# A change to a kernel

A Trainium2 kernel in raw Bass. Each change is traced through the code before it is run; then its result is given, and at the end why.

## The inputs

From the reference program:

~~~python
D_MODEL = 1024
BATCH = 1
SEQ = 1024
DEPTH = 2
N_MIXERS = 3
D_FF = 4 * D_MODEL
NORM_EPS = 1e-6
ROPE_THETA = 10000.0
OUT_SCALE = 0.5
RET_HEADS = 4
RET_DK = D_MODEL // RET_HEADS
RET_DV = 2 * RET_DK
RET_QK = RET_HEADS * RET_DK
RET_V = RET_HEADS * RET_DV
RET_CHUNK = 128
SWA_HEADS = 16
SWA_KV_HEADS = 4
SWA_HEAD_DIM = D_MODEL // SWA_HEADS
SWA_GROUP = SWA_HEADS // SWA_KV_HEADS
SWA_WINDOW = 128
GDN_QK_HEADS = 8
GDN_V_HEADS = 16
GDN_HEAD_DIM = 128
GDN_QK = GDN_QK_HEADS * GDN_HEAD_DIM
GDN_V = GDN_V_HEADS * GDN_HEAD_DIM
GDN_CONV_DIM = 2 * GDN_QK + GDN_V
GDN_CONV = 4
GDN_CHUNK = 64
N_RET = (DEPTH + N_MIXERS - 1) // N_MIXERS
N_SWA = (DEPTH + N_MIXERS - 2) // N_MIXERS
N_GDN = (DEPTH + N_MIXERS - 3) // N_MIXERS
kernel_name = "hybrid_retention_swa_gdn_trunk"
~~~

The reference program's inputs, by name, type and shape:

~~~text
x: float32 [1, 1024, 1024]
positions: int32 [1, 1024]
norm_mix: float32 [2, 1024]
norm_mlp: float32 [2, 1024]
w_up: float32 [2, 1024, 4096]
w_down: float32 [2, 4096, 1024]
ret_w_in: float32 [1, 1024, 6144]
ret_w_out: float32 [1, 2048, 1024]
swa_w_in: float32 [1, 1024, 1536]
swa_q_gain: float32 [1, 64]
swa_k_gain: float32 [1, 64]
swa_sinks: float32 [1, 16]
swa_w_out: float32 [1, 1024, 1024]
gdn_w_in: float32 [0, 1024, 6176]
gdn_conv_w: float32 [0, 4, 4096]
gdn_a_log: float32 [0, 16]
gdn_dt_bias: float32 [0, 16]
gdn_out_gain: float32 [0, 128]
gdn_w_out: float32 [0, 2048, 1024]
~~~

## The kernel

This version passes the check below. Parts that the changes do not touch are left out, as marked.

~~~python
import math
from contextlib import ExitStack
import concourse.bass as bass
from concourse import mybir
F32 = mybir.dt.float32
F32R = mybir.dt.float32r
I32 = mybir.dt.int32
ALU = mybir.AluOpType
ACT = mybir.ActivationFunctionType
AX = mybir.AxisListType
P = 128
D = 1024
# ... lines 13 to 27 left out
SW_DH = 64
SW_GQ = (SW_HEADS // SW_KV) * SW_DH
SW_COLS = SW_GQ + 2 * SW_DH
SW_NH = SW_GQ // SW_DH + 1
# ... lines 32 to 62 left out
U_BANK = {1: 4, 6: 4, 7: 4, 2: 0, 5: 2, 3: 2, 4: 6}
# ... lines 64 to 93 left out
def trunk(nc, x_in, positions, norm_mix, norm_mlp, w_up, w_down, ret_in, ret_out, sw_in, q_gain,
          k_gain, sinks, sw_out, c_ident, c_causal, c_mask, c_head, c_freq, c_freq_row, out, y_dram, x_dram, a_dram, t_dram, r_dram):
    ctx = ExitStack()
    with ctx:
        def sb(name, shape, dt=F32, stack=ctx):
            return stack.enter_context(nc.sbuf_tensor(name, shape, dt))
        def sem(name):
            return ctx.enter_context(nc.semaphore(name))
        ident = sb("ident", [P, P])
# ... lines 103 to 167 left out
            gvar = sb("gvar", [P, 1], F32, z)
            grs = sb("grs", [P, 1], F32, z)
            gtmp = sb("gtmp", [P, 1], F32, z)
            gscale = sb("gscale", [P, 1], F32, z)
            gbias = sb("gbias", [P, 1], F32, z)
        with place(146) as z:
            wqg_hi = sb("wqg_hi", [P, 4, PIECE], F32R, z)
            wqg_lo = sb("wqg_lo", [P, 4, PIECE], F32R, z)
        yn, y, yT, rope_u = xn[:, 0, 0:DV], xn[:, 0, DV:D], xn[:, 1, 0:DV], xn[:, 1, DV:D]
        posf = kq[0:1, 0, :]
        pos_i = kq[0:1, 1, :].bitcast(I32)
        work_t, turns, turnc, ang = kq[:, 0, :], kq[:, 1, :], kq[:, 2, :], kq[:, 3, :]
        aT_hi, aT_lo, wd_hi, wd_lo = [], [], [], []
        for b, (ka, kw) in enumerate(((146, 162), (112, 128), (0, 64))):
            with place(ka) as z:
                aT_hi.append(sb(f"aT_hi{b}", [P, 2, S], F32R, z))
                aT_lo.append(sb(f"aT_lo{b}", [P, 2, S], F32R, z))
            with place(kw) as z:
                wd_hi.append(sb(f"wd_hi{b}", [P, 2, D], F32R, z))
                wd_lo.append(sb(f"wd_lo{b}", [P, 2, D], F32R, z))
        op_hi, op_lo = {}, {}
        for i in range(2):
            with place(32 * i) as z:
                for side in "AB":
                    op_hi[side, i] = sb(f"op{side}_hi{i}", [P, 4, HALF], F32R, z)
                    op_lo[side, i] = sb(f"op{side}_lo{i}", [P, 4, HALF], F32R, z)
        blk, rblk = {}, {}
        for kb, names in ((64, ("B0", "B1")), (112, ("B2", "B3", "AV")), (146, ("A11", "A12", "A21", "A22"))):
            with place(kb) as z:
                for name in names:
                    blk[name] = sb(f"blk{name}", [P, 4, HALF], F32, z)
        for kb, names in ((64, ("A11", "B11")), (112, ("B12", "B22", "AV", "BV")), (146, ("A12", "B21", "A21", "A22"))):
            with place(kb) as z:
                for name in names:
                    rblk[name] = sb(f"rblk{name}", [P, 4, HALF], F32, z)
        with place(146) as z:
            uw_hi = sb("uw_hi", [P, URING, 4 * P], F32R, z)
            uw_lo = sb("uw_lo", [P, URING, 4 * P], F32R, z)
            us1 = sb("us1", [P, 2, 4, P], F32, z)
        with place(112) as z:
            h12 = sb("h12", [P, 4, HALF], F32, z)
            upost = sb("upost", [P, 4, HALF], F32, z)
            us2 = sb("us2", [P, 2, 4, P], F32, z)
            work_s = sb("work_s", [P, TT, 32], F32, z)
            ut1 = sb("ut1", [P, 4, HALF], F32, z)
# ... lines 213 to 222 stand in the diff
            sins = sb("sins", [P, TT, 32], F32, z)
        with place(32) as z:
            squares = sb("squares", [P, 2, HALF], F32, z)
# ... lines 226 to 232 stand in the diff
            qk_raw = sb("qk_raw", [P, SW_NH, SW_DH], F32, z)
            sink_b = sb("sink_b", [P, SW_HEADS], F32, z)
            hss = sb("hss", [P, SW_NH], F32, z)
            hvar = sb("hvar", [P, SW_NH], F32, z)
            hrs = sb("hrs", [P, SW_NH], F32, z)
            htmp = sb("htmp", [P, SW_NH], F32, z)
            hconst = sb("hconst", [P, 3, SW_NH], F32, z)
            smax = sb("smax", [P, 4], F32, z)
            nmax = sb("nmax", [P, 4], F32, z)
            sdif = sb("sdif", [P, 4], F32, z)
            ssum = sb("ssum", [P, 4], F32, z)
            esink = sb("esink", [P, 4], F32, z)
            den = sb("den", [P, 4], F32, z)
            rden = sb("rden", [P, 4], F32, z)
        prob = xn[:, 0, :].rearrange("p (h s n) -> p h s n", s=2, n=P)
        nqk = SW_NH * SW_DH
        qkn = scr[:, 0:nqk].rearrange("p (a d) -> p a d", d=SW_DH)
        rope_s = scr[:, nqk:2 * nqk].rearrange("p (a d) -> p a d", d=SW_DH)
        qr = scr[:, 2 * nqk:2 * nqk + SW_GQ]
        rb = scr
        ones = scr[:, D - P:D]
        grows = scr[0:4 * KT, 0:P]
        ps = ctx.enter_context(nc.psum_tensor("ps", [P, 8, HALF], F32))
        BD = (0, 1, 2, 3)
        BV, BG, BK, BSC, BO, BST, BY = 0, 1, 2, 3, 4, 5, 7
        SA, SB, SS, SP_, SO = 0, 1, 2, 4, 6
        BDS = (7, 1)
        BSTAT = 6
        BRB = (6, 6)
        raw_in = [sem(f"raw_in{i}") for i in range(RING)]
        id_in = sem("id_in")
        const_in = sem("const_in")
        passed = {"SP": sem("sp_passed"), "DVE": sem("dve_passed")}
        gain_in = sem("gain_in")
        gT_mm = sem("gT_mm")
        gT_s = sem("gT_s")
        ones_s = sem("ones_s")
        pos_in = sem("pos_in")
        freq_in = sem("freq_in")
        x_in_s = [sem(f"x_in{t}") for t in range(TT)]
        x_out_s = [sem(f"x_out_then_in_{name}") for name in ("B0", "B1", "B2", "B3", "A11", "A12")]
        w_hi = sem("w_hi")
        w_lo = sem("w_lo")
        n_tr = sem("n_tr")
        n_x0 = sem("n_x0")
# ... lines 278 to 353 left out
        sw_zero = sem("sw_zero")
# ... lines 355 to 365 left out
        sw_radd = sem("sw_radd")
        b_mm = sem("b_mm")
        sw_qhi = sem("sw_qhi")
        sw_qlo = sem("sw_qlo")
        c_mm = sem("c_mm")
# ... lines 371 to 392 left out
        def split_hi(act, m0, i, per, j, dst, shape=None):
# ... lines 394 to 397 left out
            act.activation(dst, src, ACT.Copy).then_inc(w_hi, 1)
# ... lines 399 to 437 left out
        def product(pe, bank, pairs, begin=True):
            last = None
            for i, (ah, al, bh, bl) in enumerate(pairs):
                pe.matmul(bank, ah, bh, start=(begin and i == 0), stop=False, skip_group_check=not begin)
                pe.matmul(bank, ah, bl, start=False, stop=False, skip_group_check=not begin)
                last = pe.matmul(bank, al, bh, start=False, stop=(i == len(pairs) - 1), skip_group_check=not begin)
            return last
        def tile_of(m):
            return m % KT, slice(m // KT * HALF, (m // KT + 1) * HALF)
# ... lines 447 to 471 left out
        def norm_act(act, m, final):
            k, cols = tile_of(m)
            act.wait_ge(x_add, final + m + 1)
            act.activation(hT_hi[:, k, cols], xT[:, k, cols], ACT.Copy, scale=gain(2, k)).then_inc(n_hi, 1)
# ... lines 476 to 498 left out
        def norm_rstd(dve, n, half, meanwhile=()):
            cols = slice(0, TT) if n % 2 else slice(4 * half, 4 * half + 4)
# ... lines 501 to 513 left out
        def norm_dg(dve, n, half):
            dve.tensor_tensor(dg_of(n, half).rearrange("p (j n) -> p j n", n=P),
                              ident[:].unsqueeze(1).to_broadcast([P, 4, P]),
                              rstd[:, n % 2, 4 * half:4 * half + 4].unsqueeze(2).to_broadcast([P, 4, P]),
# ... lines 518 to 524 left out
        def x_transpose_to(pe, t, k, bank, last):
            ins = pe.transpose(ps[:, bank, (t % 4) * P:(t % 4 + 1) * P], xtok[:, t, k * P:(k + 1) * P], ident[:])
# ... lines 527 to 536 left out
        def first_hi(act, m):
# ... lines 538 to 541 left out
            act.activation(hT_hi[:, k, cols], ps[:, x_bank(m), :], ACT.Copy, scale=gain(0, k)).then_inc(n_hi, 1)
        def x_slot(m):
            return (yn, y, yT, x_early[:, 0, :], x_early[:, 1, :], x_early[:, 2, :])[m % XS]
        def first_copy(act, m):
            wait(act, x_out_s[m % XS], 16 * (m // XS))
            act.wait_ge(n_lo, m + 1)
            act.activation(x_slot(m), ps[:, x_bank(m), :], ACT.Copy).then_inc(n_x0, 1)
# ... lines 549 to 564 left out
        def down(pe, g, m, b=0, banks=BD):
# ... lines 566 to 568 left out
            product(pe, ps[:, banks[m % nb], :],
                    [(wd_hi[b][:, j, k * P:(k + 1) * P], wd_lo[b][:, j, k * P:(k + 1) * P],
                      aT_hi[b][:, j, cols], aT_lo[b][:, j, cols]) for j in range(2)]).then_inc(down_mm, 1)
        def add(dve, g, m, banks=BD):
# ... lines 573 to 682 left out
        def p_hi_act(act, layer, s):
# ... lines 684 to 687 left out
            act.activation(uw(uw_hi, P_SLOT[s]), block_of(j, q), ACT.Copy).then_inc(u_hi, 1)
# ... lines 689 to 693 left out
        def u_hi_act(act, layer, p, s):
# ... lines 695 to 703 left out
            act.activation(uw(uw_hi, s % URING), weight(i, q), ACT.Copy).then_inc(u_hi, 1)
# ... lines 705 to 730 left out
        def u_pe(pe, layer, p):
            g = (PAIRS - 1) * layer + p - 1
            first = isinstance(p, int) and p == 1
            for s in range(OPS):
# ... lines 735 to 750 left out
                product(pe, ps[:, U_BANK[i] + q, :],
                        [(uw_hi[:, s % URING, k * P:(k + 1) * P], uw_lo[:, s % URING, k * P:(k + 1) * P],
                          bh[i][:, k, :], bl[i][:, k, :]) for k in range(4)], begin=i in (1, 2, 4, 5)).then_inc(u_mm, 1)
        def u_copy_act(act, layer, p, i, q):
# ... lines 755 to 763 left out
            act.activation(keep(kind, q), ps[:, U_BANK[1] + q, :], ACT.Copy).then_inc(u_cp, 1)
        def u_add_dve(dve, layer, p, c, q):
# ... lines 766 to 776 left out
            dst, bank = keep(kind_of(p, c), q), ps[:, U_BANK[i] + q, :]
            if c in (11, 21):
                dve.tensor_tensor(dst, bank, keep(source, q), ALU.add).then_inc(u_add, 1)
            else:
                dve.tensor_tensor(dst, keep(source, q), bank, ALU.subtract).then_inc(u_add, 1)
# ... lines 782 to 799 left out
        def p_half(pe, layer, r, b):
# ... lines 801 to 806 left out
            return product(pe, ps[:, P_BANK[layer][r], :],
# ... lines 808 to 855 left out
        def b_hi_act(act, layer, i, kk, final):
            n = 2 * layer + 1
            if i in FROM_X:
                k, src = x_of(i, kk)
                act.wait_ge(x_add, final + 4 * FROM_X.index(i) + kk + 1)
                act.activation(bh[i][:, kk, :], src, ACT.Copy, scale=gain(n, k)).then_inc(nb_hi[i], 1)
            else:
# ... lines 863 to 872 left out
                act.activation(bh[i][:, kk, :], src, ACT.Copy).then_inc(nb_hi[i], 1)
# ... lines 874 to 882 left out
        def h12_act(act, layer, kk, final):
            act.wait_ge(down_mm, final + TILES)
            act.wait_ge(x_add, final + KT + kk + 1)
            act.activation(h12[:, kk, :], xT[:, kk, HALF:S], ACT.Copy, scale=gain(2 * layer + 1, kk)).then_inc(n_h12, 1)
# ... lines 887 to 978 left out
        def rb_sp(sp, layer):
# ... lines 980 to 985 left out
            else:
                sp.wait_ge(b_mm, TT * SW_KV)
# ... lines 988 to 1126 left out
        def piece_of(h):
            return slice(4 // PARTS * h, 4 // PARTS * (h + 1))
# ... lines 1129 to 1164 left out
        def op_hi_act(act, layer, n, h, side):
# ... lines 1166 to 1176 left out
            act.activation(op_hi[side, (n + 1) % 2][:, piece_of(h), :], part(layer, name, h), ACT.Copy).then_inc(op_hi_s, 1)
# ... lines 1178 to 1192 left out
        def op_pe(pe, layer, n):
# ... lines 1194 to 1196 left out
            for m in range(4):
# ... lines 1198 to 1201 left out
                i, c = (n + 1) % 2, slice(m * P, (m + 1) * P)
                product(pe, ps[:, op_bank(n, m), :],
# ... lines 1204 to 1299 left out
        def out_transpose(pe, m):
# ... lines 1301 to 1303 left out
            for j in range(4):
                last = pe.transpose(ps[:, 4 + m % 4, j * P:(j + 1) * P],
                                    xT[:, k, m // KT * HALF + j * P:m // KT * HALF + (j + 1) * P], ident[:])
# ... lines 1307 to 1318 left out
        def out_act_tile(act, m):
            act.wait_ge(n_tr, TILES + m + 1)
            act.activation(out_place(m), ps[:, 4 + m % 4, :].rearrange("p (j n) -> p j n", n=P), ACT.Copy).then_inc(o_ev, 1)
# ... lines 1322 to 1325 left out
        def qk_pair(pe, h, i):
# ... lines 1327 to 1335 left out
            for a in range(2):
# ... lines 1337 to 1340 left out
                last = product(pe, ps[:, 2 * (i % 2) + a, :],
# ... lines 1342 to 1345 left out
        def qk_first(pe, i, meanwhile={}):
            which, half = i % 2, i // 2
            cols = slice(half * HALF, (half + 1) * HALF)
# ... lines 1349 to 1351 left out
            for k in range(KT):
# ... lines 1353 to 1356 left out
                for a in range(2):
# ... lines 1358 to 1360 left out
                    bank = ps[:, 2 * which + a, :]
                    pe.matmul(bank, wh, hT_hi[:, k, cols], start=(k == 0), stop=False)
                    pe.matmul(bank, wh, hT_lo[:, k, cols], start=False, stop=False)
                    last = pe.matmul(bank, wl, hT_hi[:, k, cols], start=False, stop=(k == KT - 1))
# ... lines 1365 to 1367 left out
        def vg_product(pe, n, bank, w_h, w_l):
            return product(pe, ps[:, bank, :],
# ... lines 1370 to 1385 left out
        def y_transpose(pe, h, n):
            pe.wait_ge(y_s, NCH * h + n + 1)
            wait(pe, yT_s, NCH * h + n)
            for j in range(4):
                last = pe.transpose(ps[:, BY, j * P:(j + 1) * P], y[:, j * P:(j + 1) * P], ident[:])
            last.then_inc(yt_mm, 1)
        def scores_pe(pe, h, n):
            k = NCH * h + n
            cols = slice(n * CH, (n + 1) * CH)
# ... lines 1395 to 1400 left out
            for j in range(2):
                last = pe.transpose(ps[:, BK, j * P:(j + 1) * P], kq[:, j, cols], ident[:])
# ... lines 1403 to 1406 left out
        def chunk_pe(pe, h, n):
# ... lines 1408 to 1416 left out
            last = product(pe, ps[:, BO, :], [(sc_hi[:], sc_lo[:], v_hi[:], v_lo[:])])
            if n:
                pe.wait_ge(st_lo_s, (NCH - 1) * h + n)
                last = product(pe, ps[:, BO, :],
                               [(q_hi[:, j, :], q_lo[:, j, :], st_hi[:, j, :], st_lo[:, j, :]) for j in range(2)], begin=False)
            last.then_inc(o_mm, 1)
            if n < NCH - 1:
                pe.wait_ge(k_lo_s, k + 1)
                wait(pe, st_upd, (NCH - 1) * h + n)
                for j in range(2):
                    last = product(pe, ps[:, BST + j, :],
# ... lines 1428 to 1432 left out
        def first_pe(pe):
# ... lines 1434 to 1440 left out
            pe.transpose(ps[:, 5, 0:4 * KT], grows, ident[0:4 * KT, 0:4 * KT]).then_inc(gT_mm, 1)
# ... lines 1442 to 1488 left out
        def v_hi_act(act, h, n):
# ... lines 1490 to 1494 left out
            act.activation(v_hi[:], ps[:, BV, :], ACT.Copy, scale=hv[:, n:n + 1]).then_inc(v_hi_s, 1)
# ... lines 1496 to 1500 left out
        def yT_act(act, h, n):
# ... lines 1502 to 1504 left out
            act.activation(yT, ps[:, BY, :], ACT.Copy).then_inc(yT_s, 1)
# ... lines 1506 to 1509 left out
        def scores_act(act, h, n):
            k = NCH * h + n
            cols = slice(n * CH, (n + 1) * CH)
# ... lines 1513 to 1515 left out
            act.activation(q_hi[:], kq[:, 2:4, cols], ACT.Copy).then_inc(q_hi_s, 1)
            act.wait_ge(kt_mm, k + 1)
            act.activation(k_hi[:], ps[:, BK, 0:DK], ACT.Copy).then_inc(k_hi_s, 1)
            act.wait_ge(sc_masked, k + 1)
            act.activation(sc_hi[:], sc[:], ACT.Copy).then_inc(sc_hi_s, 1)
        def chunk_act(act, h, n, before_end):
# ... lines 1522 to 1531 left out
            if n < NCH - 1:
                act.wait_ge(st_upd, (NCH - 1) * h + n + 1)
                act.activation(st_hi[:], state[:], ACT.Copy, scale=hc[:, 3:4]).then_inc(st_hi_s, 1)
# ... lines 1535 to 1556 left out
        def rope_dve(dve, h, i, first):
# ... lines 1558 to 1561 left out
            cols = slice(half * HALF, (half + 1) * HALF)
# ... lines 1563 to 1574 left out
        def rope_pool(pool, h, i, first):
            half, which = (i // 2, i % 2) if first else (i % 2, i // 2)
            cols = slice(half * HALF, (half + 1) * HALF)
# ... lines 1578 to 1595 left out
        def chunk_dve(dve, h, n, before_end):
            k = NCH * h + n
            cols = slice(n * CH, (n + 1) * CH)
# ... lines 1599 to 1666 left out
        def scale_tables(dve, half):
            dve.wait_ge(n_rb, half + 1)
            cols = slice(half * HALF, (half + 1) * HALF)
            for table_ in (cosr, sinr):
                dve.tensor_tensor(table_[:, cols], ps[:, BRB[half], :], table_[:, cols], ALU.mult).then_inc(tab_r, 1)
        def head_dve(dve, h, last, first=False):
# ... lines 1673 to 1799 left out
        KC = SW_HEADS * SW_DH
        VC = KC + SW_KV * SW_DH
        def sw_sp_in(sp, g):
            for j in range(2):
                load_piece(sp, PC_SW, g, SW_PIECES, j, sw_w[:, :, bass.ds(SW_GQ * g + j * P, P)], P)
            for j in range(2):
# ... lines 1806 to 1809 left out
                dst = raw[:, 2 + j, 0:KT * SW_DH].rearrange("p (k n) -> p k n", n=SW_DH)
                sp.dma_start(dst, sw_w[:, :, bass.ds(c + SW_DH * g, SW_DH)]).then_inc(raw_in[2 + j], 16)
# ... lines 1812 to 1819 left out
        def sw_piece(j):
            if j < 2:
                return (raw[:, j, :].rearrange("p (k n) -> p k n", n=P),
                        ws_hi[:, :, j * P:(j + 1) * P], ws_lo[:, :, j * P:(j + 1) * P])
            if j < 4:
                c = SW_GQ + (j - 2) * SW_DH
                return (raw[:, j, 0:KT * SW_DH].rearrange("p (k n) -> p k n", n=SW_DH),
                        ws_hi[:, :, c:c + SW_DH], ws_lo[:, :, c:c + SW_DH])
            k, c = j % 2, (j - 4) // 2 * HALF
            return raw[:, j - 4, 0:HALF], wd_hi[1][:, k, c:c + HALF], wd_lo[1][:, k, c:c + HALF]
        def sw_split_hi(act, g, j):
            arrived(act, PC_SW, g, SW_PIECES, j)
            src, hi, _ = sw_piece(j)
            act.activation(hi, src, ACT.Copy).then_inc(w_hi, 1)
        def sw_split_lo(dve, g, j):
            dve.wait_ge(w_hi, WC_SW + SW_PIECES * g + j + 1)
            src, hi, lo = sw_piece(j)
            dve.tensor_tensor(lo, src, hi.bitcast(F32), ALU.subtract).then_inc(w_lo, 1)
        def a_pe(pe, g, t):
            i = TT * g + t
            if t == 0:
                pe.wait_ge(w_lo, WC_SW + SW_PIECES * g + 4)
                if isinstance(g, int) and g == 0:
                    pe.wait_ge(x_add, TILES * DG_SW - 3)
            if isinstance(g, int) and g == 0 and t == 4:
                hT_ready(pe, 1)
            wait(pe, sw_vlo, i)
            pairs = [(hT_hi[:, k, t * P:(t + 1) * P], hT_lo[:, k, t * P:(t + 1) * P], ws_hi[:, k, :], ws_lo[:, k, :])
                     for k in range(KT)]
            if isinstance(g, int) and i == 0:
                for k in range(KT):
                    pe.wait_ge(n_lo, TILES + k + 1)
                    last = product(pe, ps[:, SA, 0:SW_COLS], pairs[k:k + 1], begin=k == 0)
                last.then_inc(a_mm, 1)
            else:
                product(pe, ps[:, SA, 0:SW_COLS], pairs).then_inc(a_mm, 1)
        def b_pe(pe, g, t):
            i = TT * g + t
            pe.wait_ge(sw_radd, i + 1)
            wait(pe, sw_qlo, 2 * i)
            if isinstance(g, int) and i == 0:
                pe.wait_ge(x_add, TILES * DG_SW - 2)
            ahead = 2 if t == TT - 1 and not (isinstance(g, int) and g == SW_KV - 1) else 0
            if not isinstance(i, int) or i > 5:
                pe.wait_ge(x_add, TILES * DG_SW + 2 * (i - 5) + ahead)
# ... lines 1865 to 1880 stand in the diff
            for s in range(2):
                wait(pe, sw_plo, 2 * (i - 1) + s + 1)
                if isinstance(g, int) and i == 0:
                    pe.wait_ge(x_add, TILES * DG_SW)
                for hh in range(4):
                    last = pe.transpose(ps[:, SP_ + s, hh * P:(hh + 1) * P], prob[:, hh, s, :], ident[:])
                last.then_inc(d_mm, 1)
        def e_pe(pe, g, t):
            i = TT * g + t
            pe.wait_ge(sw_plo, 2 * (i + 1))
            wait(pe, sw_olo, i)
            if isinstance(g, int) and i == 0:
                pe.wait_ge(n_var, 4)
            pairs = []
            for s in range(2):
                vs = t % 4 if t % 2 == s else (t - 1) % 4
                for odd in range(2):
                    c = slice(2 * SW_DH * vs + SW_DH * (1 - odd), 2 * SW_DH * vs + SW_DH * (3 - odd))
                    pairs.append((vp_hi[:, c], vp_lo[:, c], pT_hi[:, s, odd::2, :], pT_lo[:, s, odd::2, :]))
            product(pe, ps[:, SO, 0:2 * P].rearrange("p (j n) -> p j n", n=P), pairs).then_inc(e_mm, 1)
        def f_pe(pe, g, q, c):
            if c == 0:
                if isinstance(g, int) and g == 0 and q == 0:
                    pe.wait_ge(n_var, 5)
                pe.wait_ge(sw_olo, TT * g + 4 * (q // 4) + 4)
                if q == 0:
                    pe.wait_ge(w_lo, WC_SW + SW_PIECES * g + 6)
                if q == 2:
                    pe.wait_ge(w_lo, WC_SW + SW_PIECES * g + 8)
            down(pe, DG_SW + g, 2 * q + c, 1, BDS)
        def v_cols(t):
            c = SW_DH * (2 * (t % 4) + 1)
            return slice(c, c + SW_DH)
        def sq_act(act, g, t):
            i = TT * g + t
            act.wait_ge(a_mm, i + 1)
            wait(act, sw_rcos, i)
            wait(act, sw_rsin, i)
            if isinstance(g, int) and i == 0:
                act.wait_ge(u_relu, 8 * PAIRS)
            if isinstance(g, int) and g == 0 and t % 4 == 0:
                act.wait_ge(n_rsq, RSQ * (4 + t // 4))
            act.activation(qkn, ps[:, SA, 0:SW_NH * SW_DH].rearrange("p (a d) -> p a d", d=SW_DH),
                           ACT.Square, scale=rstd[:, 0, t:t + 1]).then_inc(sw_sq, 1)
        def copy_act(act, g, t):
            i = TT * g + t
            act.wait_ge(a_mm, i + 1)
            wait(act, sw_norm, i)
            act.activation(qk_raw[:], ps[:, SA, 0:SW_NH * SW_DH].rearrange("p (a d) -> p a d", d=SW_DH),
                           ACT.Copy, scale=rstd[:, 0, t:t + 1]).then_inc(sw_raw, 1)
            wait(act, e_mm, i - 2)
            act.activation(vp_hi[:, v_cols(t)], ps[:, SA, SW_GQ + SW_DH:SW_COLS],
                           ACT.Copy, scale=rstd[:, 0, t:t + 1]).then_inc(sw_vhi, 1)
        def prob_act(act, g, t):
            i = TT * g + t
            act.wait_ge(sw_den, 2 * (i + 1))
# ... lines 1937 to 1949 stand in the diff
                act.wait_ge(d_mm, 2 * i + s + 1)
                wait(act, e_mm, i)
                act.activation(pT_hi[:, s, :, :], ps[:, SP_ + s, :].rearrange("p (j n) -> p j n", n=P),
                               ACT.Copy).then_inc(sw_phi, 1)
        def exp_act(act, g, t):
            i = TT * g + t
            act.wait_ge(sw_max, 5 * (i + 1))
            wait(act, sw_den, 2 * i)
            for hh in range(4):
                act.activation(prob[:, hh, :, :], prob[:, hh, :, :], ACT.Exp, bias=nmax[:, hh:hh + 1],
                               accum_out=ssum[:, hh:hh + 1]).then_inc(sw_exp, 1)
            act.activation(esink[:], sdif[:], ACT.Exp).then_inc(sw_exp, 1)
        def oT_act(act, g, t):
            i = TT * g + t
            act.wait_ge(e_mm, i + 1)
            act.wait_ge(down_mm, TILES * (DG_SW + g - (0 if isinstance(g, int) and g == 0 else 1)) +
                        (0 if isinstance(g, int) and g == 0 else KT * (t // 4 + 1)))
            act.activation(aT_hi[1][:, :, t * P:(t + 1) * P], ps[:, SO, 0:2 * P].rearrange("p (j n) -> p j n", n=P),
                           ACT.Copy).then_inc(sw_ohi, 1)
        def qkT_dve(dve, g, t):
# ... lines 1970 to 1977 stand in the diff
            dve.wait_ge(sw_phi, 2 * i + s + 1)
            dve.tensor_tensor(pT_lo[:, s, :, :], ps[:, SP_ + s, :].rearrange("p (j n) -> p j n", n=P),
                              pT_hi[:, s, :, :].bitcast(F32), ALU.subtract).then_inc(sw_plo, 1)
        def mask_half(dve, g, t, j):
            i = TT * g + t
            b = 2 if t == 0 else (1 if t % 2 else 0)
            if isinstance(g, int) and i == 0 and j == 0:
                dve.wait_ge(sw_const, 16 * (SW_NH + 2))
            dve.wait_ge(c_mm, 2 * i + j + 1)
            wait(dve, d_mm, 2 * i)
            mask = swmask[:, b:b + 2, :].rearrange("p s n -> p (s n)").unsqueeze(1).to_broadcast([P, 2, 2 * P])
            dve.scalar_tensor_tensor(prob[:, 2 * j:2 * j + 2, :, :].rearrange("p h s n -> p h (s n)"),
                                     ps[:, SS + j, :].rearrange("p (h n) -> p h n", h=2),
                                     SW_DH ** -0.5, mask, ALU.mult, ALU.add).then_inc(sw_masked, 1)
        def max_dve(dve, g, t, j):
            i = TT * g + t
            dve.wait_ge(sw_masked, 2 * i + j + 1)
            wait(dve, sw_exp, 5 * i)
            dve.tensor_reduce(smax[:, 2 * j:2 * j + 2], prob[:, 2 * j:2 * j + 2, :, :].rearrange("p h s n -> p h (s n)"),
                              axis=AX.X, op=ALU.max).then_inc(sw_max, 1)
        def sink_dve(dve, g, t, step):
            i = TT * g + t
            if step == 0:
                dve.wait_ge(sw_max, 5 * i + 2)
                dve.tensor_tensor(smax[:], smax[:], sink_b[:, bass.ds(4 * g, 4)], ALU.max).then_inc(sw_max, 1)
            else:
                dve.wait_ge(sw_max, 5 * i + 3)
                dve.tensor_scalar(nmax[:], smax[:], -1.0, None, ALU.mult).then_inc(sw_max, 1)
                dve.tensor_tensor(sdif[:], sink_b[:, bass.ds(4 * g, 4)], smax[:], ALU.subtract).then_inc(sw_max, 1)
        def den_dve(dve, g, t):
            i = TT * g + t
            dve.wait_ge(sw_exp, 5 * (i + 1))
            wait(dve, sw_prob, 2 * i)
            dve.tensor_tensor(den[:], ssum[:], esink[:], ALU.add).then_inc(sw_den, 1)
            dve.wait_ge(sw_den, 2 * i + 1)
            dve.reciprocal(rden[:], den[:]).then_inc(sw_den, 1)
        def vlo_dve(dve, g, t):
            i = TT * g + t
            dve.wait_ge(sw_sq, i + 1)
            dve.wait_ge(sw_vhi, i + 1)
            dve.scalar_tensor_tensor(vp_lo[:, v_cols(t)], ps[:, SA, SW_GQ + SW_DH:SW_COLS], rstd[:, 0, t:t + 1],
                                     vp_hi[:, v_cols(t)].bitcast(F32), ALU.mult, ALU.subtract).then_inc(sw_vlo, 1)
        def var_dve(dve, g, t):
            i = TT * g + t
            dve.wait_ge(sw_sq, i + 1)
            dve.tensor_reduce(hss[:], qkn, axis=AX.X, op=ALU.add).then_inc(sw_var, 1)
            dve.wait_ge(sw_var, 3 * i + 1)
            wait(dve, sw_norm, i)
            dve.tensor_scalar(hvar[:], hss[:], HSCALE / SW_DH, HSCALE * EPS, ALU.mult, ALU.add).then_inc(sw_var, 1)
            dve.wait_ge(sw_var, 3 * i + 2)
            rsqrt_seed(dve, hvar[:], hrs[:]).then_inc(sw_var, 1)
        def scale_dve(dve, g, t):
            i = TT * g + t
            dve.wait_ge(sw_rsq, REST * (i + 1))
            dve.wait_ge(sw_gain, i + 1)
            dve.tensor_tensor(qkn, qk_raw[:],
                              hrs[:].unsqueeze(2).to_broadcast([P, SW_NH, SW_DH]), ALU.mult).then_inc(sw_norm, 1)
            dve.wait_ge(sw_norm, i + 1)
            wait(dve, sw_radd, i)
            if isinstance(g, int) and i == 0:
                dve.wait_ge(tab_act, 3)
            dve.tensor_tensor(rope_s.rearrange("p a (e d) -> p a e d", e=2), qkn.rearrange("p a (e d) -> p a e d", e=2),
                              sins[:, t, :].unsqueeze(1).unsqueeze(1).to_broadcast([P, SW_NH, 2, SW_DH // 2]),
                              ALU.mult).then_inc(sw_rsin, 1)
        def rope_sw_pool(pool, g, t, between=None):
            i = TT * g + t
            h = SW_DH // 2
            nq = SW_NH - 1
            if isinstance(g, int) and i == 0:
                pool.wait_ge(sw_const, 16 * (SW_NH + 2))
            pool.wait_ge(sw_raw, i + 1)
# ... lines 2049 to 2055 stand in the diff
            pool.wait_ge(sw_norm, i + 1)
            wait(pool, b_mm, i)
            if isinstance(g, int) and i == 0:
# ... lines 2059 to 2076 stand in the diff
            half = prob[:, 0:2, :, :].rearrange("p h s n -> p h (s n)")
            dve.tensor_tensor(half, half, rden[:, 0:2].unsqueeze(2).to_broadcast([P, 2, 2 * P]),
                               ALU.mult).then_inc(sw_prob, 1)
        def oT_dve(dve, g, t):
            i = TT * g + t
            dve.wait_ge(sw_ohi, i + 1)
            dve.tensor_tensor(aT_lo[1][:, :, t * P:(t + 1) * P], ps[:, SO, 0:2 * P].rearrange("p (j n) -> p j n", n=P),
                              aT_hi[1][:, :, t * P:(t + 1) * P].bitcast(F32), ALU.subtract).then_inc(sw_olo, 1)
        SW_FINAL = TILES * (DG_SW + SW_KV - 1)
        def fill_pe(pe, m):
            down(pe, DG_SW - 1, m, 1, FILL)
        def fill_dve(dve, m):
            add(dve, DG_SW - 1, m, FILL)
        def last_norm_act(act, m):
            norm_act(act, m, TILES * (DG_SW - 1))
        def first_steps_pe(pe, s):
            if s == 0:
                norm_stat_pe(pe, 2, 0)
                a_pe(pe, 0, 0)
                fill_pe(pe, FILLED)
            if s == 1:
                a_pe(pe, 0, 1)
                b_pe(pe, 0, 0)
                fill_pe(pe, FILLED + 1)
                c_pe(pe, 0, 0)
        LAST = SW_KV - 1
        def drain_tile(pe, m):
            down(pe, DG_SW + LAST, m, 1, BDS)
        def drain_pe(pe, s):
            if s == TT:
                b_pe(pe, LAST, TT - 1)
                d_pe(pe, LAST, TT - 2)
                c_pe(pe, LAST, TT - 1)
                e_pe(pe, LAST, TT - 2)
                for m in range(4, KT):
                    drain_tile(pe, m)
            else:
                d_pe(pe, LAST, TT - 1)
                pe.wait_ge(sw_vlo, TT * SW_KV)
                for r in range(2):
                    p_pe(pe, 1, r, (0,))
                e_pe(pe, LAST, TT - 1)
                p_pe(pe, 1, 2, (0,))
                pe.wait_ge(sw_olo, TT * SW_KV)
                for r in range(3):
                    for m in (KT + 2 * r, KT + 2 * r + 1):
# ... lines 2123 to 2338 left out
        def _(sp):
            sp.dma_start(pos_i, positions).then_inc(pos_in, 16)
            sp.dma_start(ident[:], c_ident).then_inc(id_in, 16)
# ... lines 2342 to 2396 left out
        def _(act):
# ... lines 2398 to 2405 left out
                    for t in range(4, TT):
                        first_sq(act, t)
                first_hi(act, m)
                if m > 1:
                    first_out(act, m - 2)
                if m and m != KT:
                    first_copy(act, m - 1)
                if m == 2:
                    first_sq(act, 3)
                if m == 4:
                    weights(2)
                if m == 6:
                    weights(3)
                if m == KT - 1:
                    first_copy(act, m)
                    act.wait_ge(tab, 10)
                    act.activation(sinr[:], turns, ACT.Sin).then_inc(tab_act, 1)
                    act.wait_ge(tab, 17)
                    act.activation(cosr[:], turnc, ACT.Sin).then_inc(tab_act, 1)
            first_out(act, TILES - 2)
            first_copy(act, TILES - 1)
            first_out(act, TILES - 1)
            head_act(act, 0, True, False)
            with act.Fori(1, HEADS - 1) as h:
                head_act(act, h, False, False)
            head_act(act, HEADS - 1, False, True)
            yT_act(act, HEADS - 1, NCH - 1)
            out_block_act(act)
            final = TILES * (RN - 1)
            act.wait_ge(down_mm, final)
            for s in range(4):
                p_hi_act(act, 0, s)
            for m in range(TILES):
                edge_act(act, 0, m, final)
                if m == 11:
                    p_hi_act(act, 0, 4)
            def tables_act():
                act.wait_ge(stab, 10)
                act.activation(sins[:], sins[:], ACT.Sin).then_inc(tab_act, 1)
                act.wait_ge(stab, 17)
                act.activation(coss[:], coss[:], ACT.Sin).then_inc(tab_act, 1)
            plain_act(act, 0, 5, final)
            up_act(act, 0)
            down_act(act, 0, tables_act)
            for j in range(4):
# ... lines 2451 to 2457 stand in the diff
            down_act(act, 1, lambda: None)
            for m in range(TILES):
                out_act_tile(act, m)
        @block.vector
        def _(dve):
            dve.wait_ge(pos_in, 16)
            dve.tensor_copy(posf, pos_i).then_inc(tab, 1)
            dve.wait_ge(freq_in, 16)
            dve.wait_ge(gT_mm, 1)
            for c in range(2):
                dve.tensor_scalar(ang[:, c * HALF:(c + 1) * HALF], ps[:, 6 + c, :], freq[:], None, ALU.mult).then_inc(tab, 1)
            dve.wait_ge(gT_mm, 2)
            dve.tensor_copy(gT[:], ps[:, 5, 0:4 * KT]).then_inc(gT_s, 1)
            angles_ = table(dve, tab, 3, ang, turns, work_t, 0.0) + table(dve, tab, 10, ang, turnc, work_t, 0.25)
            for step in angles_[:4]:
                step()
            for m in range(KT):
                first_low(dve, m)
                if m >= 2:
                    for step in angles_[2 * m:2 * m + 2]:
                        step()
            norm_rstd(dve, 0, 0)
            dve.wait_ge(n_rsq, RSQ)
            norm_dg(dve, 0, 0)
            dve.wait_ge(const_in, 32)
            dve.wait_ge(tab_act, 2)
            scale_tables(dve, 0)
            head_dve(dve, 0, False, True)
            with dve.Fori(1, HEADS - 1) as h:
                head_dve(dve, h, False)
            head_dve(dve, HEADS - 1, True)
            out_block_dve(dve)
            final = TILES * (RN - 1)
            for m in range(TILES):
                add(dve, RN - 1, m)
                if m < 2:
                    p_lo_dve(dve, 0, m)
                if 2 <= m < 10:
                    edge_low(dve, 0, m - 2)
                if m in (10, 11):
                    p_lo_dve(dve, 0, m - 8)
                if m >= 12:
                    edge_low(dve, 0, m - 4)
            p_lo_dve(dve, 0, 4)
            for m in range(12, TILES):
                edge_low(dve, 0, m)
            plain_dve(dve, 0, 5)
            def angles(step):
                if step == 0:
                    dve.wait_ge(freq_in, 48)
                    dve.tensor_copy(pos_sf[:], pos_si[:]).then_inc(stab, 1)
                else:
                    dve.wait_ge(stab, 1)
                    dve.tensor_tensor((sins, coss)[step - 1][:], pos_sf[:].unsqueeze(2).to_broadcast([P, TT, 32]),
                                      freq_row[:].unsqueeze(1).to_broadcast([P, TT, 32]), ALU.mult).then_inc(stab, 1)
            table_steps = ([lambda i=i: angles(i) for i in range(3)] +
                           table(dve, stab, 3, sins[:], sins[:], work_s[:], 0.0) +
                           table(dve, stab, 10, coss[:], coss[:], work_s[:], 0.25))
            def tables(s):
                if 3 <= s < 12:
                    for step in table_steps[2 * (s - 3):2 * (s - 3) + 2]:
                        step()
            def attention_weights(m):
                if m < 4:
                    sw_split_lo(dve, 0, m)
            up_dve(dve, 0, tables)
            down_dve(dve, 0, lambda: finish_dve(dve, DG_SW - 1, attention_weights))
            sw_steps("dve", dve)
            plain_dve(dve, 1, 6)
            up_dve(dve, 1, lambda s: None)
            down_dve(dve, 1, lambda: [add(dve, DG_M1 + D_LAST, m) for m in range(TILES)])
        @block.gpsimd
        def _(pool):
            pool.memset(ones, 1.0).then_inc(ones_s, 1)
            for j in range(4):
                split_lo(pool, 0, 0, RET_PIECES, j, wqg_lo[:, j, :], wqg_hi[:, j, :])
            head_pool(pool, 0, True)
            with pool.Fori(1, HEADS) as h:
                head_pool(pool, h)
# ... lines 2537 to 2545 stand in the diff
            norm_pool(pool, 2, 1, (1, 2, 3))
            sw_steps("pool", pool)
            norm_pool(pool, 3, 0)
            norm_pool(pool, 3, 1)
        @block.tensor
        def _(pe):
            head_pe(pe, 0, True)
            for h in range(1, HEADS):
                head_pe(pe, h, False)
            pe.wait_ge(k_lo_s, NCH * HEADS)
            out_pe(pe, 0, 0, lambda m: y_transpose(pe, HEADS - 1, NCH - 1) if m == 3 else None)
            out_pe(pe, 1, 1)
            for n in range(7):
                op_pe(pe, RET, n)
            out_pe(pe, 2, 0)
            out_pe(pe, RN - 1, 1)
            up_pe(pe, 0, 0)
            down_pe(pe, 0, None)
            sw_steps("pe", pe)
            up_pe(pe, 1, 3)
            down_pe(pe, 1, out_behind(pe))
_INS = ["x", "positions", "norm_mix", "norm_mlp", "w_up", "w_down", "ret_w_in", "ret_w_out", "swa_w_in",
        "swa_q_gain", "swa_k_gain", "swa_sinks", "swa_w_out"]
def _constants():
    import numpy as np
    i = np.arange(P)
    causal = (i[:, None] <= i[None, :]).astype(np.float32)
    cur = np.where(i[None, :] <= i[:, None], 0.0, NEG)
    prev = np.where(i[None, :] > i[:, None], 0.0, NEG)
    mask = np.stack([cur, prev, cur, np.full((P, P), NEG)], axis=1).astype(np.float32)
    head = np.zeros((P, HEADS, 4), np.float32)
    for h in range(HEADS):
        log_gamma = math.log1p(-(2.0 ** (-5.0 - h)))
        head[:, h, 0] = np.exp(-log_gamma * (i + 1)) * DK ** -0.5
        head[:, h, 1] = np.exp(log_gamma * (i + 1))
        head[:, h, 2] = np.exp(2 * log_gamma * (i + 1))
        head[:, h, 3] = np.exp(log_gamma * CH)
    freq = lambda d: np.float32(THETA) ** (-np.arange(0, d, 2, dtype=np.float32) / np.float32(d))
    return {"c_ident": np.eye(P, dtype=np.float32), "c_causal": causal, "c_mask": mask, "c_head": head,
            "c_freq": freq(DK).astype(np.float32).reshape(P, 1),
            "c_freq_row": np.ascontiguousarray(np.broadcast_to(freq(SW_DH).astype(np.float32), (P, 32)))}
def kernel(**inputs):
    import numpy as np
    from concourse import bacc
    from concourse.bass_utils import run_bass_kernel_spmd
# ... lines 2591 to 2606 left out
~~~

## The check

Each version is built for the chip and then run in the instruction-level simulator with its race detector on. The run must end, and the outputs must be finite and agree with the reference within bounds. A version can fail by a data race, a semaphore race, a deadlock, NaN or inf, wrong values, a read of memory that it has not written, or a refusal by the build. The simulator fills memory that was never written with NaN and refuses most reads of bytes that still belong to an earlier tile.

## Change 1, to the kernel above

~~~diff
--- before.py
+++ after.py
@@ -213,10 +213,9 @@
         with place(64) as z:
             pT_hi = sb("pT_hi", [P, 2, 4, P], F32R, z)
             pT_lo = sb("pT_lo", [P, 2, 4, P], F32R, z)
-            kT_hi = sb("kT_hi", [P, 2, 2, P], F32R, z)
-            kT_lo = sb("kT_lo", [P, 2, 2, P], F32R, z)
-            qT_hi = sb("qT_hi", [P, 2, P], F32R, z)
-            qT_lo = sb("qT_lo", [P, 2, P], F32R, z)
+            kT_hi = sb("kT_hi", [P, 2, P], F32R, z)
+            kT_lo = sb("kT_lo", [P, 2, P], F32R, z)
+            qT = sb("qT", [P, 2, 2, P], F32R, z)
             swmask = sb("swmask", [P, 4, P], F32, z)
         with place(144) as z:
             coss = sb("coss", [P, TT, 32], F32, z)
@@ -226,7 +225,7 @@
         with place(146) as z:
             ws_hi = sb("ws_hi", [P, KT, SW_COLS], F32R, z)
             ws_lo = sb("ws_lo", [P, KT, SW_COLS], F32R, z)
-            kr = sb("kr", [P, 3, SW_DH], F32, z)
+            kr = sb("kr", [P, 2, SW_DH], F32, z)
             vp_hi = sb("vp_hi", [P, 9 * SW_DH], F32R, z)
             vp_lo = sb("vp_lo", [P, 9 * SW_DH], F32R, z)
             qkgain = sb("qkgain", [P, SW_NH, SW_DH], F32, z)
@@ -1865,16 +1864,17 @@
             krf = kr[:, :, :].rearrange("p a d -> p (a d)")
             for j in range(2):
                 pe.transpose(ps[:, SB, j * P:(j + 1) * P], qr[:, j * P:(j + 1) * P], ident[:])
-            pe.transpose(ps[:, SB, 2 * P:3 * P], krf[:, SW_DH:3 * SW_DH], ident[:])
-            pe.transpose(ps[:, SB, 3 * P:4 * P], krf[:, 0:2 * SW_DH], ident[:]).then_inc(b_mm, 1)
+            pe.transpose(ps[:, SB, 2 * P:3 * P], krf, ident[:]).then_inc(b_mm, 1)
         def c_pe(pe, g, t):
             i = TT * g + t
             pe.wait_ge(sw_qlo, 2 * (i + 1))
             for j in range(2):
                 wait(pe, sw_masked, 2 * (i - 1) + j + 1)
-                product(pe, ps[:, SS + j, :],
-                        [(qT_hi[:, j, :], qT_lo[:, j, :], kT_hi[:].rearrange("p e s n -> p (e s n)"),
-                          kT_lo[:].rearrange("p e s n -> p (e s n)"))]).then_inc(c_mm, 1)
+                for e in range(2):
+                    bank = ps[:, SS + j, 2 * P * e:2 * P * (e + 1)]
+                    pe.matmul(bank, qT[:, e, j, :], kT_hi[:].rearrange("p s n -> p (s n)"), start=True, stop=False)
+                    last = pe.matmul(bank, qT[:, e, j, :], kT_lo[:].rearrange("p s n -> p (s n)"), start=False, stop=True)
+                last.then_inc(c_mm, 1)
         def d_pe(pe, g, t):
             i = TT * g + t
             pe.wait_ge(sw_prob, 2 * (i + 1))
@@ -1937,13 +1937,17 @@
             for hh in (2, 3):
                 last = act.activation(prob[:, hh, :, :], prob[:, hh, :, :], ACT.Copy, scale=rden[:, hh:hh + 1])
             last.then_inc(sw_prob, 1)
+        def q_rows(e):
+            return slice(SW_DH * e, SW_DH * (e + 1))
         def qkT_act(act, g, t):
             i = TT * g + t
             act.wait_ge(b_mm, i + 1)
             wait(act, c_mm, 2 * i)
             tr = ps[:, SB, :].rearrange("p (j n) -> p j n", n=P)
-            act.activation(qT_hi[:], tr[:, 0:2, :], ACT.Copy).then_inc(sw_qhi, 1)
-            act.activation(kT_hi[:, :, t % 2, :], tr[:, 2:4, :], ACT.Copy).then_inc(sw_qhi, 1)
+            for e in range(2):
+                last = act.activation(qT[q_rows(e), e, :, :], tr[q_rows(e), 0:2, :], ACT.Copy)
+            last.then_inc(sw_qhi, 1)
+            act.activation(kT_hi[:, t % 2, :], tr[:, 2, :], ACT.Copy).then_inc(sw_qhi, 1)
         def pT_act(act, g, t):
             i = TT * g + t
             for s in range(2):
@@ -1970,8 +1974,11 @@
             i = TT * g + t
             tr = ps[:, SB, :].rearrange("p (j n) -> p j n", n=P)
             dve.wait_ge(sw_qhi, 2 * i + 2)
-            dve.tensor_tensor(qT_lo[:], tr[:, 0:2, :], qT_hi[:].bitcast(F32), ALU.subtract).then_inc(sw_qlo, 1)
-            dve.tensor_tensor(kT_lo[:, :, t % 2, :], tr[:, 2:4, :], kT_hi[:, :, t % 2, :].bitcast(F32),
+            for e in range(2):
+                last = dve.tensor_tensor(qT[q_rows(1 - e), e, :, :], tr[q_rows(e), 0:2, :],
+                                         qT[q_rows(e), e, :, :].bitcast(F32), ALU.subtract)
+            last.then_inc(sw_qlo, 1)
+            dve.tensor_tensor(kT_lo[:, t % 2, :], tr[:, 2, :], kT_hi[:, t % 2, :].bitcast(F32),
                               ALU.subtract).then_inc(sw_qlo, 1)
         def pT_dve(dve, g, t, s):
             i = TT * g + t
@@ -2049,7 +2056,7 @@
             pool.tensor_tensor(qk_raw[:], qk_raw[:], qkgain[:], ALU.mult).then_inc(sw_gain, 1)
             pool.wait_ge(sw_var, 3 * (i + 1))
             if isinstance(g, int) and i == 0:
-                pool.wait_ge(sw_zero, 8)
+                pool.wait_ge(sw_zero, 5)
             rsqrt_rest(pool, sw_rsq, REST * i, hvar[:], hrs[:], htmp[:])
             if between:
                 between()
@@ -2059,18 +2066,19 @@
                 pool.wait_ge(tab_act, 4)
             x4 = qkn.rearrange("p a (e d) -> p a e d", e=2)
             q4 = qr.rearrange("p (a e d) -> p a e d", e=2, d=h)
-            k3 = kr[:, 1, :].rearrange("p (e d) -> p e d", e=2)
+            k3 = kr[:].rearrange("p a (e d) -> p a e d", e=2)
             pool.tensor_tensor(q4, x4[:, 0:nq], coss[:, t, :].unsqueeze(1).unsqueeze(1).to_broadcast([P, nq, 2, h]),
                                ALU.mult)
-            pool.tensor_tensor(k3, x4[:, nq], coss[:, t, :].unsqueeze(1).to_broadcast([P, 2, h]),
+            pool.tensor_tensor(k3, x4[:, nq].unsqueeze(1).to_broadcast([P, 2, 2, h]),
+                               coss[:, t, :].unsqueeze(1).unsqueeze(1).to_broadcast([P, 2, 2, h]),
                                ALU.mult).then_inc(sw_rcos, 1)
             pool.wait_ge(sw_rcos, i + 1)
             pool.wait_ge(sw_rsin, i + 1)
             s4 = rope_s.rearrange("p a (e d) -> p a e d", e=2)
             pool.tensor_tensor(q4[:, :, 0, :], q4[:, :, 0, :], s4[:, 0:nq, 1, :], ALU.subtract)
             pool.tensor_tensor(q4[:, :, 1, :], q4[:, :, 1, :], s4[:, 0:nq, 0, :], ALU.add)
-            pool.tensor_tensor(k3[:, 0, :], k3[:, 0, :], s4[:, nq, 1, :], ALU.subtract)
-            pool.tensor_tensor(k3[:, 1, :], k3[:, 1, :], s4[:, nq, 0, :], ALU.add).then_inc(sw_radd, 1)
+            pool.tensor_tensor(k3[:, :, 0, :], k3[:, :, 0, :], s4[:, nq, 1, :].unsqueeze(1).to_broadcast([P, 2, h]), ALU.subtract)
+            pool.tensor_tensor(k3[:, :, 1, :], k3[:, :, 1, :], s4[:, nq, 0, :].unsqueeze(1).to_broadcast([P, 2, h]), ALU.add).then_inc(sw_radd, 1)
         def prob_dve(dve, g, t):
             i = TT * g + t
             dve.wait_ge(sw_den, 2 * (i + 1))
@@ -2451,7 +2459,7 @@
                 sw_split_hi(act, 0, j)
             for m in range(FILLED):
                 norm_act(act, m, TILES * (DG_SW - 1))
-            act.wait_ge(sw_zero, 5)
+            act.wait_ge(sw_zero, 2)
             sw_steps("act", act)
             plain_act(act, 1, 6, SW_FINAL)
             up_act(act, 1)
@@ -2537,9 +2545,9 @@
             norm_pool(pool, 1, 0)
             norm_pool(pool, 1, 1)
             pool.wait_ge(down_mm, TILES * (DG_SW - 1))
-            for z in (kr, kT_hi, kT_lo, vp_hi, vp_lo):
+            for z in (vp_hi, vp_lo):
                 flat = z[:].rearrange({2: "p a -> p a", 3: "p a b -> p (a b)", 4: "p a b c -> p (a b c)"}[len(z.shape)])
-                pool.memset(flat if z is kr else flat.bitcast(F32), 0.0).then_inc(sw_zero, 1)
+                pool.memset(flat.bitcast(F32), 0.0).then_inc(sw_zero, 1)
             for j, c in enumerate(HCONST):
                 pool.memset(hconst[:, j, :], c).then_inc(sw_zero, 1)
             norm_pool(pool, 2, 0)
~~~

### Trace

1. Hunks in order.
 - Place 64: `kT_hi`, `kT_lo` lose the e axis and become [P,2,P]. `qT_hi`/`qT_lo` become one `qT` [P,2,2,P]. `swmask` moves.
 - Place 146: `kr` goes from 3 to 2 blocks of 64, and later tensors move.
 - `b_pe`: three transposes into bank SB=1 instead of four.
 - `c_pe`: `product` becomes four matmuls per bank SS+j; `c_mm`.
 - `qkT_act`: two half-partition copies plus one k copy; `sw_qhi`.
 - `qkT_dve`: two partition-crossing subtractions plus k; `sw_qlo`.
 - Pool: `sw_zero` wait 8 to 5; the rope writes k twice; `sw_rcos`, `sw_radd`.
 - ACT: `sw_zero` wait 5 to 2. The memsets of `kr`, `kT_hi`, `kT_lo` go.

2. Algebra. Is the product still q·k? `kr` holds [k,k], so after the transpose rows 0-63 and 64-127 of `tr[:, 2, :]` both hold kT. For e=0, `qT[0:64, 0, j]` is the hi part of head 2j and `qT[64:128, 0, j]` receives tr[0:64] minus that hi, the lo part of the same head. For e=1, hi sits in rows 64-127 and lo in rows 0-63, both of head 2j+1. Contraction over 128 rows with `kT_hi` gives (qhi+qlo)·khi, and with `kT_lo` gives (qhi+qlo)·klo. That is all three old terms plus lo·lo. Columns 256e..256e+255 hold (s n) of head 2j+e, exactly what `mask_half` reads with h=2.

3. Accumulation bits. Does the e=1 `start=True` harm e=0? The e=0 group has issued both its matmuls by then. The Trainium skill's PSUM page says a first matmul clears bits over the bank and leaves data, and PSUM writes land in issue order. Only an open group would be hurt, and none is open. 256 fp32 columns are 1 KiB, inside one bank.

4. Shapes. `krf` is [P,128], so the transpose writes columns 256-383 of SB. Column block 3 is no longer written; does anything still read it? `qkT_act` and `qkT_dve` read `0:2` and `2` only. The Pool output `kr[:]` is viewed as [P,2,2,32]; the inputs are `x4[:, nq]` [P,2,32] broadcast to [P,2,2,32] and cos likewise. The add and subtract operate on [P,2,32] with s4 broadcast over the copy axis. No PSUM operand reaches Pool.

5. Pool values and order. k3 becomes k*cos; after waits on `sw_rcos` and `sw_rsin`, half 0 subtracts s4 half 1 and half 1 adds s4 half 0, for both copies. The two ops touch disjoint halves, and each Q7 core rereads only its own partitions. The last op increments `sw_radd`, which `b_pe` waits on. `wait(pool, b_mm, i)` guards the overwrite of `kr`; the k3 multiply writes both copies, so they are complete and need no zero fill.

6. Operand legality. ACT copies PSUM rows 64e.. to SBUF rows 64e.., 64 partitions each, starting at 0 or 64. The DVE op reads one PSUM tensor and one SBUF tensor at start 64e and writes start 64(1-e). One PSUM input is the permitted number, and there is only one SBUF input, so the two-quadrant hang does not arise. A differing output quadrant appears on the Vector page only as a cause for holding an instruction. The output is 4-byte F32R in SBUF. Every `qT` byte is written: rows e by ACT, rows 1-e by DVE.

7. Same-engine overlap in the e loop. DVE e=0 reads `qT[0:64,0]` and writes `qT[64:128,0]`; e=1 reads `qT[64:128,1]` and writes `qT[0:64,1]`. These are disjoint. Only the last of each pair increments. ACT and DVE are strict FIFO, so the increment on the second stands for both.

8. Counts for i=0: `sw_qhi` 1, 2; DVE waits 2; `sw_qlo` 1, 2; `c_pe` waits 2; `c_mm` 1, 2. For i=1: ACT waits `c_mm` 2 before rewriting `qT` and `kT_hi[:,1]`; DVE follows through `sw_qhi` 4. For i=31: `c_mm` reaches 64. `b_pe(i)` waits `sw_qlo` 2i before rewriting SB. ACT and DVE do not meet on SB, because DVE waits for both ACT increments.

9. `sw_zero`. The sources are now vp_hi, vp_lo and three hconst fills (hconst is [P,3,SW_NH]), total 5. ACT waits 2, meaning both vp fills; Pool waits 5. Both targets shift by three, like the removed fills. The vp memsets still come after `pool.wait_ge(down_mm, TILES * (DG_SW - 1))`, so ACT's ordering behind the old groups through this semaphore survives. Any further wait on `sw_zero` would be in omitted lines.

10. Removed zeros: who writes `kT_hi[:, 1, :]` before the first `c_pe`? At g=0, t=0 only slot 0 is written, yet the matmul reads `p (s n)`, both slots. So slot 1 holds old bytes. Addresses: pT_hi and pT_lo take 4 KiB each, so kT_hi is at 72-73 KiB and kT_lo at 73-74 KiB. The earlier `wd_lo[2]` spans 72-80 KiB, and blk `B1` and rblk `B11` also span 72-80. All are full-partition work tensors of the preceding stages, so the bytes should be finite rather than NaN. Their fill sites are partly omitted.

11. Does that stale content reach a result? At t=0, `b = 2` selects mask blocks 2 and 3: `cur` for s=0 and `np.full((P, P), NEG)` for s=1. The stale score is finite, is scaled by 1/8 and added to NEG; exp gives 0 if NEG is large, as the same mask already has to do for g≥1, where slot 1 holds the previous group's t=7 keys. For those groups nothing ever zeroed slot 1, so correctness always rested on the mask. NEG itself is in an omitted line. The vp zeros, needed structurally, are kept.

12. Is the stale read ordered? The old writers of `wd_lo[2]`/B1 fed PE matmuls, so PE had waited for them. The next writer, ACT at i=1, waits `c_mm` 2, after both reads; DVE follows ACT. No unordered pair appears in printed lines.

13. Layout. Place 64: kT saves 2 KiB, `qT` equals the old pair at 2 KiB, and `swmask` moves from 78 to 76 KiB, still within the same earlier tensors. Place 146: ws ends at 170 KiB; kr is 512 bytes, so vp and the rest drop 256 bytes. The tail smax..rden may fall just below 178 KiB, into the end of `wd_lo[0]`. Could a late reader be there? smax is written after `c_mm`, and the PE down products using buffer 0 come earlier on its ordered stream; the fill products use buffer 1. Later `uw` reuse depends on omitted URING and P_SLOT; other small tensors already lie in that same 2 KiB.

14. Weighing. No certain fault was found. The riskiest new access is the read of unzeroed `kT_hi[:, 1, :]`/`kT_lo` at g=0, t=0, closed by `b = 2 if t == 0` with the full-NEG block, provided the bytes are finite. Second is the small layout shift. If it fails, NaN or an uninitialised read from slot 1 would be first. The forecast is a pass.

Verdict before the run: it passes the check (chance of passing: 80 in 100).

### Result

The version read memory that it had not written, or went out of bounds.

~~~text
RuntimeError: Attempt to read data for sbuf tensor kT_hi (id: 143) accessed memory that's potentially conflicting with
  - wd_lo2 (line 99, 
~~~

## Trying a fix

Step 10 found the read, and steps 10 and 11 wrongly excused it as finite and masked: at `g` 0, `t` 0, `c_pe` reads `kT_hi[:, 1, :]`, bytes last owned by `wd_lo2` (72 to 80 KiB). Those bytes must be written first, so both k memsets and both `sw_zero` counts are needed.

~~~diff
--- before.py
+++ after.py
@@ -2057,5 +2057,5 @@
             pool.wait_ge(sw_var, 3 * (i + 1))
             if isinstance(g, int) and i == 0:
-                pool.wait_ge(sw_zero, 5)
+                pool.wait_ge(sw_zero, 7)
             rsqrt_rest(pool, sw_rsq, REST * i, hvar[:], hrs[:], htmp[:])
             if between:
@@ -2460,5 +2460,5 @@
             for m in range(FILLED):
                 norm_act(act, m, TILES * (DG_SW - 1))
-            act.wait_ge(sw_zero, 2)
+            act.wait_ge(sw_zero, 4)
             sw_steps("act", act)
             plain_act(act, 1, 6, SW_FINAL)
@@ -2546,5 +2546,5 @@
             norm_pool(pool, 1, 1)
             pool.wait_ge(down_mm, TILES * (DG_SW - 1))
-            for z in (vp_hi, vp_lo):
+            for z in (kT_hi, kT_lo, vp_hi, vp_lo):
                 flat = z[:].rearrange({2: "p a -> p a", 3: "p a b -> p (a b)", 4: "p a b c -> p (a b c)"}[len(z.shape)])
                 pool.memset(flat.bitcast(F32), 0.0).then_inc(sw_zero, 1)
~~~

The fills write both slots of `kT_hi` and `kT_lo` before ACT passes `sw_zero` 4; DVE and PE follow through `sw_qhi` and `sw_qlo`. Four fills and three `hconst` fills make the Pool target 7. `kr` needs none, since both copies are written. No space is added. The remaining risk is a second fault that the first hid: the DVE writes that cross partitions, the unincremented first operations of the pairs, or the shifted tensors at place 146. A pass is likely. Chance of passing: 85 in 100.

The patched version passed the check.

The pass confirms that the missing first write of `kT_hi` was the fault. No run tested the `kT_lo` fill alone, and the patched version was not run on a chip. The message itself names `wd_lo2` after "potentially conflicting with". The patch cures the fault with the kernel's former fills and order. It gives up two of the three dropped memsets; the `kr` fill stays out.

## Why change 1 failed

The rule is the stated check: most reads of an earlier tile's bytes are refused, whatever they hold, and this matmul's read is one of them. Before the change, the whole-tensor fills took these bytes over before the first product.

On a chip (not run), the stale columns get the mask block `np.full((P, P), NEG)`, because `b = 2 if t == 0`. Real scores rely on the same `NEG` in every diagonal tile, so finite leftovers would likely be suppressed and only the checker objects.

The trace in hindsight. Step 10 asked only whether the bytes are "finite rather than NaN". The check has a second rule, that it "refuses most reads of bytes that still belong to an earlier tile", and finite contents do not satisfy it. Step 11 answered whether the value reaches a result, and step 14 closed the read with the mask "provided the bytes are finite"; neither addresses ownership.

Step 11's comparison with g≥1 is true but no cover: there slot 1 holds `kT_hi`'s own t=7 write. At g=0 in the passing kernel the removed memset supplied that first write. Setting `kT_hi[:, t % 2, :]` beside the whole-tensor `kT_hi[:]` in `c_pe`, with the memset gone, showed the failure before the run. The fallback in step 14, an uninitialised read from slot 1, was the actual result but was ranked below a pass.

The layout shift in step 13 is also in the patched version, which passed.

To carry over. When a change removes a zero fill, check that every byte of the first read has been written under that tensor's own name. A mask that discards the value does not make the read legal for this checker.
